# A change to a kernel

A Trainium2 kernel in raw Bass. Each change is traced through the code before it is run; then its result is given, and at the end why.

## The inputs

From the reference program:

~~~python
D_MODEL = 1024
BATCH = 1
SEQ = 256
DEPTH = 2
EPS = 1e-6
GRID_W = 64
D_MIX = D_MODEL
HEAD_DIM = 64
ATT_HEADS = (D_MIX // 2) // HEAD_DIM
ATT_KV_HEADS = 2
ATT_GROUP = ATT_HEADS // ATT_KV_HEADS
ATT_WIDTH = ATT_HEADS * HEAD_DIM
KV_WIDTH = ATT_KV_HEADS * HEAD_DIM
ATT_SCALE = HEAD_DIM ** -0.5
Q_BLOCK = 128
ROPE_THETA = 10000.0
ROPE_AXIS_DIM = HEAD_DIM // 2
HGRN_WIDTH = D_MIX // 4
HGRN_DK = 64
HGRN_DV = 64
HGRN_HEADS = HGRN_WIDTH // HGRN_DV
HGRN_CHUNK = 16
CONV_WIDTH = D_MIX - ATT_WIDTH - HGRN_WIDTH
CONV_KERNEL = 31
CONV_PAD = (CONV_KERNEL - 1) // 2
D_FF = 4 * D_MODEL
IN_COLS = ATT_WIDTH + 2 * KV_WIDTH + 5 * HGRN_WIDTH + 2 * CONV_WIDTH
N_A_LAYERS = DEPTH // 2
N_B_LAYERS = DEPTH - N_A_LAYERS
DN_ALPHA = (2.0 * DEPTH) ** 0.25
DN_BETA = (8.0 * DEPTH) ** -0.25
LN_EPS = 1e-5
HEAD_NORM_EPS = 1e-6
MIX_WIDTH = D_MODEL
MEM_LEN = 256
MEM_HEADS = 4
MEM_HEAD_DIM = D_MODEL // 16
MEM_WIDTH = MEM_HEADS * MEM_HEAD_DIM
GLA_HEADS = 4
GLA_GATE_RANK = 16
def setup_inputs(seed=0):
    out = dict(first_inputs(seed))
    for name, value in second_inputs(seed + 1).items():
        if name != "x":
            out[name + "_2"] = value
    return out
def setup_inputs(seed=0):
    import zlib
    import numpy as np
    out = dict(_drawn_inputs(seed))
    spreads = {}
    factors = {'q_norm': 5.952,
     'k_norm': 6.797,
     'conv_ln_b': 4.442,
     'a_b_gate_2': 8.0,
     'a_norm_g_2': 21.918}
    for name, (base, spread) in spreads.items():
        noise = np.random.default_rng([zlib.crc32(name.encode()), seed]).standard_normal(out[name].shape)
        drawn = base * np.exp(spread * noise) if base else spread * noise
        out[name] = jnp.asarray(drawn.astype(out[name].dtype))
    for name, factor in factors.items():
        out[name] = (out[name] * factor).astype(out[name].dtype)
    return out
~~~

## The kernel

This version passes the check below. Parts that the changes do not touch are left out, as marked.

~~~python
from contextlib import ExitStack
import numpy as np
import concourse.bass as bass
from concourse import mybir
F32 = mybir.dt.float32
BF16 = mybir.dt.bfloat16
F32R = mybir.dt.float32r
I32 = mybir.dt.int32
U32 = mybir.dt.uint32
ALU = mybir.AluOpType
ACT = mybir.ActivationFunctionType
AX = mybir.AxisListType
P = 128
TOK = 256
TT = TOK // P
D = 1024
KT = D // P
DEPTH = 2
HP = 2048
SLOTS = 4
HEAD = 64
# ... lines 22 to 31 left out
GLA_H, GLA_K, GLA_V, GLA_C = 4, 96, 192, 64
MEM_H = 4
# ... lines 34 to 42 left out
PAIRS = KEYS // 2
# ... lines 44 to 57 left out
N_MEM = 2 * DEPTH
N_IN, N_OUT, N_UP, N_DOWN = 10, 4, 16, 16
N_FIRST = N_IN + N_OUT + N_UP + N_DOWN
N_MIX2, N_WQ, N_DENSE, N_SHARED = [11, 10], 8, 2 * PAIRS, 6
N_SECOND = [m + N_OUT + N_WQ + N_DENSE for m in N_MIX2]
HP_FIRST = [N_MEM + l * N_FIRST for l in range(DEPTH)]
HP_SHARED = N_MEM + DEPTH * N_FIRST + N_SECOND[0]
HP_SECOND = [N_MEM + DEPTH * N_FIRST, HP_SHARED + N_SHARED]
# ... lines 66 to 90 left out
        self.eng, self.own, self.count = eng, own, {}
    def mark(self, ins, s=None, n=1):
        s = self.own if s is None else s
        self.count[s.name] = self.count.get(s.name, 0) + n
        ins.then_inc(s, n)
        return self.count[s.name]
    def step(self, ins, s=None):
        s = self.own if s is None else s
        self.eng.wait_ge(s, self.mark(ins, s))
def build(nc, stream, x_in, mem_in, const_in, par_in, lb_in, par2_in, wg2_in, mask_in, lev_in, rows_in, sk_in, out):
    ctx = ExitStack()
    with ctx:
        sems = {}
        def sem(name):
            if name not in sems:
                sems[name] = ctx.enter_context(nc.semaphore(name))
            return sems[name]
# ... lines 108 to 117 left out
        HI = [at(f"hi{i}", [P, HP], F32R) for i in range(SLOTS)]
        LO = [at(f"lo{i}", [P, HP], F32R) for i in range(SLOTS)]
        XH = at("xh", [P, KT, TOK], F32R)
        XL = at("xl", [P, KT, TOK], F32R)
        cst0 = cursor[0]
        CST = at("cst", [P, N_CONST])
        SMALL = at("small", [P, 112])
# ... lines 125 to 157 left out
        PM = at("pm", [P, 3, 2, TOK], off=r1)
# ... lines 159 to 172 left out
        def flat(t):
            return t.rearrange("p a b -> p (a b)")
# ... lines 175 to 178 left out
        MIX2 = at("mix2", [P, KT, TOK])
        KVL = at("kvl", [P, 1024])
        QM = at("qm", [P, 2, TOK])
        PM2 = at("pm2", [P, 2, 2, TOK])
        PT2 = at("pt2", [P, 2, 2, TOK])
        both = cursor[0]
        GO2 = at("go2", [P, TT, 768], off=both)
        GSQ = at("gsq", [P, GLA_V], off=both + 6144)
# ... lines 187 to 189 left out
        GR = at("gr", [P, TT, 768])
        LG = at("lg", [P, 4, TOK])
        KTD = at("ktd", [P, 4, TOK], off=cursor[0] - 4096)
        GO = at("go", [P, TT, 768], off=cursor[0] - 4096)
        RG = at("rg", [P, TT, 768], off=cursor[0] + 2048)
# ... lines 195 to 200 left out
        STA = at("sta", [P, 4, GLA_V])
# ... lines 202 to 254 left out
        AL = [at(f"al{i}", [P, 512], F32R) for i in range(2)]
        G = [at(f"g{i}", [P, STORES, GB, STORE]) for i in range(2)]
        assert cursor[0] <= end
        cursor[0] = hot0
        OB = [at(f"ob{i}", [P, UNIT, KEYS]) for i in range(HOT)]
        OA = [at(f"oa{i}", [P, UNIT, KEYS]) for i in range(HOT)]
        assert cursor[0] <= end
        tab = [nc.dram_tensor(f"gate_table{l}", [STORES, KEYS, KEYS * STORE], F32).ap() for l in range(DEPTH)]
        x_scr = nc.dram_tensor("x_scratch", [P, TT, D], F32).ap()
# ... lines 264 to 270 stand in the diff
        hi_ready, lo_ready, hp_used = sem("hi_ready"), sem("lo_ready"), sem("hp_used")
        read_out = [True] * N_HP
        for l in range(DEPTH):
            for i in range(N_DOWN - 4):
                read_out[HP_FIRST[l] + N_IN + N_OUT + N_UP + i] = False
            for i in range(N_DENSE):
                read_out[HP_DENSE[l] + i] = False
        def reads_before(i):
            return sum(read_out[j] for j in range(i % 4, i, 4))
        def evicted(eng, i, it=0):
            eng.wait_ge(bank_free[i % 4], reads_before(i) + 1 + it)
        block = ctx.enter_context(nc.Block())
        @block.sync
        def _(sp):
            sp.dma_start(X[:], mem_in.rearrange("(t p) d -> p t d", p=P)).then_inc(sem("mem_loaded"), 16)
            for i in range(SLOTS):
# ... lines 287 to 289 left out
            rounds = N_HP // SLOTS
            with sp.Fori(1, rounds) as g:
                for i in range(SLOTS):
                    sp.wait_ge(lo_ready, g * SLOTS + (i + 1 - SLOTS))
                    sp.dma_start(RAW[:, i, :], stream[g * SLOTS + i]).then_inc(raw_loaded[i], 16)
            for i in range(SLOTS * rounds, N_HP):
                sp.wait_ge(lo_ready, i + 1 - SLOTS)
                sp.dma_start(RAW[:, i % SLOTS, :], stream[i]).then_inc(raw_loaded[i % SLOTS], 16)
# ... lines 298 to 300 left out
        def eight_heads_act(act, a, l, extra, between):
            def exps(n):
# ... lines 303 to 307 left out
                for qt in range(2):
                    ins = act.activation(PM[:, n % 3, qt, :], SB[n % 3][:, 256 * qt:256 * qt + 256], ACT.Exp, scale=HEAD ** -0.5,
                                         bias=SMALL[:, c + 2 + qt:c + 3 + qt], accum_out=SMALL[:, c + 4 + qt:c + 5 + qt])
# ... lines 311 to 317 left out
            for n in range(8):
# ... lines 319 to 328 left out
                between(n)
            out_(7)
            act.wait_ge(sem("o_ready"), 8 * l + 8)
        def attention_act(act, a, g0, heads, scale, dst, part, PM=PM, PT=PT, between=lambda n: None, panel=lambda n: None):
            def tail(n):
# ... lines 334 to 336 left out
                panel(n + 1)
# ... lines 338 to 340 left out
            for n in range(heads):
# ... lines 342 to 346 left out
                for qt in range(2):
                    ins = act.activation(PM[:, g % 2, qt, :], M[g % 2][:, 256 * qt:256 * qt + 256], ACT.Exp,
                                         scale=scale, bias=SMALL[:, c + 2 + qt:c + 3 + qt], accum_out=SMALL[:, c + 4 + qt:c + 5 + qt])
                a.mark(ins, sem("exp_ready"))
                if n == 0:
                    panel(0)
                if n >= 1:
                    tail(n - 1)
                between(n)
# ... lines 356 to 358 left out
        def _(act):
            a = Steps(act, sem("act_step"))
            nxt = [0]
            def hi(i, it=0):
                act.wait_ge(raw_loaded[i % SLOTS], 16 * (i // SLOTS + 1) + it * 16)
                if i >= SLOTS:
                    act.wait_ge(hp_used, i + 1 - SLOTS + it * SLOTS)
                act.activation(HI[i % SLOTS][:], RAW[:, i % SLOTS, :], ACT.Copy).then_inc(hi_ready, 1)
            def hi_to(n):
                while nxt[0] < min(n, N_HP):
                    hi(nxt[0])
                    nxt[0] += 1
# ... lines 371 to 382 left out
            def sigmoid(t, signal):
                a.step(act.activation(t, t, ACT.Ln, bias=1.0))
                a.mark(act.activation(t, t, ACT.Exp, scale=-1.0), signal)
            def rms_rows(junk):
                for tt in range(TT):
                    a.step(act.activation(junk[:, tt, :], X[:, tt, :], ACT.Square, accum_out=SMALL[:, tt:tt + 1]))
                rstd(SMALL[:, 2:4], SMALL[:, 0:2], D, EPS, sem("row_rstd"))
# ... lines 390 to 395 left out
            a.step(act.activation(LBS[:, 0:8], LBS[:, 0:8], ACT.Exp), sem("lb_exp"))
# ... lines 397 to 400 left out
            for l in range(DEPTH):
# ... lines 402 to 404 left out
                for i in (2 * l, 2 * l + 1):
                    act.wait_ge(hp_used, i + 1)
                    act.activation(KVM[:, 512 * (i % 2):512 * (i % 2) + 512], PS[i % 4][:], ACT.Copy).then_inc(bank_free[i % 4], 1)
# ... lines 408 to 411 left out
            for l in range(DEPTH):
# ... lines 413 to 418 left out
                act.wait_ge(hp_used, h0)
# ... lines 420 to 422 left out
                def diags(n0, n1):
                    for n in range(n0, n1):
# ... lines 425 to 427 left out
                        a.mark(act.activation(DG[:, n % DIAGS, :], cst("ident"), ACT.Copy, scale=par(l, "cw", n)), sem("diag_ready"))
                def qk_rstd(j):
                    n = 512 if j < 2 else 256
                    act.wait_ge(sem("qss_done"), 3 * l + j + 1)
                    rstd(flat(QK3[:])[:, 512 * j:512 * j + n], M[2][:, 0:n], HEAD, EPS, sem("qrs_ready"))
                for u in range(N_IN):
                    hi_to(h0 + u + 4)
                    i = h0 + u
                    act.wait_ge(hp_used, i + 1)
# ... lines 437 to 447 left out
                    if u in (2, 3, 8):
                        evicted(act, i)
                        sigmoid(EG[:] if u == 8 else E[:, u - 2, :], sem("gates_ready"))
# ... lines 451 to 462 left out
                sigmoid(SCN[:], sem("scn_ready"))
                diags(taps[3], taps[4])
                act.wait_ge(sem("hss_done"), l + 1)
                rstd(TB[:], M[3][:], HEAD, EPS, sem("hrs_ready"))
# ... lines 467 to 469 left out
                def conv_silu(n):
                    if n == 4:
                        act.wait_ge(sem("cvar_done"), l + 1)
                        rstd(XX[:, 1, 0:256], PS[1][:, 256:512], 256, EPS, sem("crs_ready"))
                    elif n == 5:
                        act.wait_ge(sem("cy_ready"), l + 1)
                        a.step(act.activation(EG[:], AC[:], ACT.Exp, scale=-1.0))
                        sigmoid(EG[:], sem("ceg_ready"))
                    elif n == 6:
                        act.wait_ge(sem("mix_ready"), l + 1)
                        a.mark(act.activation(flat(XH[:, 4:8, :]), flat(MIXF[:, 4:8, :]), ACT.Copy), sem("mixh_ready"))
                eight_heads_act(act, a, l, more_diags, conv_silu)
                a.step(act.activation(flat(XH[:, 0:4, :]), flat(MIXF[:, 0:4, :]), ACT.Copy), sem("mixh_ready"))
                h1 = h0 + N_IN + N_OUT
                hi_to(h1 + 2)
                for u in range(4):
                    evicted(act, h1 - 4 + u)
                rms_rows(XS2)
                hi_to(h1 + 3)
                xh_evict(2 + 2 * l, lambda k: par(l, "norm_mlp", k))
                with act.Fori(0, N_UP // 4) as it:
                    for u in range(4):
                        hi(h1 + u + 3, it)
                        act.wait_ge(hp_used, h1 + u + 1 + it * 4)
                        act.wait_ge(sem("hid_ready"), 16 * l + u + 1 + it * 4)
                        act.activation(RB[:, u % 2, :], PS[(h1 + u) % 4][:], ACT.Relu).then_inc(bank_free[(h1 + u) % 4], 1)
                        evicted(act, h1 + u, it)
# ... lines 497 to 499 left out
                hi_to(h1 + N_UP + N_DOWN + 2)
            for l in range(DEPTH):
                s0 = HP_SECOND[l]
                act.wait_ge(sem("x_ready"), 2 * l + 1)
                act.wait_ge(hp_used, HP_SHARED if l > 0 else s0)
# ... lines 505 to 507 left out
                hi_to(HP_SHARED + 2 if l > 0 else s0 + 3)
                xh_evict(5 + 2 * l)
                if l > 0:
                    for u in range(N_SHARED):
                        hi_to(HP_SHARED + u + 4)
                        i = HP_SHARED + u
                        act.wait_ge(hp_used, i + 1)
                        b = PS[i % 4]
# ... lines 516 to 520 left out
                def mixing_panel(u):
                    hi_to(s0 + u + 4)
                    i = s0 + u
                    act.wait_ge(hp_used, i + 1)
                    b = PS[i % 4]
                    if l == 0 and u >= 5:
                        t, j = (GV, u - 5) if u < 8 else (GR, u - 8)
                        ins = act.activation(t[:, :, 256 * j:256 * j + 256], b[:].rearrange("p (t n) -> p t n", t=2), ACT.Copy)
                    else:
                        t = (QM if u == 4 else GQ[:, 2 * u:2 * u + 2, :] if u < 2 else GK[:, 2 * u - 4:2 * u - 2, :]) if l == 0 \
                            else QM if u == 0 else QD[:, 2 * u - 2:2 * u, :]
                        ins = act.activation(flat(t[:] if t is QM else t), b[:], ACT.Copy)
                    ins.then_inc(bank_free[i % 4], 1)
                k96 = slice(0, GLA_K)
                if l == 0:
                    for u in range(4):
                        mixing_panel(u)
                    act.wait_ge(sem("gpre_read"), 1)
                    act.wait_ge(sem("mix_loaded0"), 64)
                    for h in range(4):
                        ins = act.activation(EXA[k96, h, :], M[h // 2][k96, 256 * (h % 2):256 * (h % 2) + 256], ACT.Abs, bias=P2[k96, h:h + 1])
                    a.step(ins)
                    a.step(act.activation(flat(EXB[k96]), flat(EXA[k96]), ACT.Exp, scale=-1.0))
                    a.step(act.activation(flat(EXA[k96]), flat(EXB[k96]), ACT.Ln, bias=1.0), sem("lsig_ready"))
                    mixing_panel(4)
                    act.wait_ge(sem("cum_ready"), 1)
                    a.mark(act.activation(flat(EXA[k96]), flat(B[k96]), ACT.Exp, scale=1.0 / 16))
                    a.mark(act.activation(flat(EXB[k96]), flat(B[k96]), ACT.Exp, scale=-1.0 / 16))
                    a.mark(act.activation(flat(KE[k96]), flat(KE[k96]), ACT.Exp, scale=1.0 / 16))
                    a.step(act.activation(BL[k96], B[k96].rearrange("p h (n c) -> p (h n) c", c=GLA_C)[:, :, GLA_C - 1], ACT.Exp, scale=1.0 / 16), sem("gexp_ready"))
                    mixing_panel(5)
# ... lines 552 to 583 stand in the diff
                        if kt % 2 == 1:
                            a.mark(ins, sem("mix_high0"))
                else:
                    def slot_out(sl):
                        act.wait_ge(sem("dpt_done"), sl + 1)
                        a.mark(act.activation(flat(PTD[:]), M[2][:], ACT.Copy), sem("dpt_ready"))
                        if p1 + sl < N_MIX2[l]:
                            mixing_panel(p1 + sl)
                        act.wait_ge(sem("dpv_done"), sl + 1)
                        a.mark(act.activation(MIX2[:, sl, :], M[3][:, 0:256], ACT.Copy), sem("do_ready"))
                    for n in range(2 * SLOT_H):
                        act.wait_ge(sem("dnb_ready"), n + 1)
                        c = 48 + 2 * (n % 2)
                        a.mark(act.activation(S3[:, n % 2, :], S3[:, n % 2, :], ACT.Exp, scale=KEYS ** -0.5, bias=SMALL[:, c:c + 1],
                                              accum_out=SMALL[:, c + 1:c + 2]), sem("dexp_ready"))
# ... lines 599 to 601 left out
                    mix_high(0, SLOT_H - 1)
                    mix_high(6, 8)
                    slot_out(SLOT_H - 1)
                    act.wait_ge(sem("do_ready"), SLOT_H)
                    mix_high(SLOT_H - 1, SLOT_H)
                    hi_to(s0 + N_MIX2[l] + 3)
                w0 = s0 + N_MIX2[l] + N_OUT
                hi_to(w0 + 3)
                act.wait_ge(sem("ln_var"), 2 * l + 1)
                rstd(SMALL[:, 60:62], SMALL[:, 56:60].rearrange("p (t k) -> p t k", k=2)[:, :, 1], 1, LN_EPS, sem("ln_rstd"))
# ... lines 612 to 617 left out
                hi_to(w0 + 3)
                xh_evict(6 + 2 * l)
                for u in range(N_WQ):
                    hi_to(w0 + u + 4)
                    i = w0 + u
                    act.wait_ge(hp_used, i + 1)
                    act.activation(flat(QP[:, 2 * u:2 * u + 2, :]), PS[i % 4][:], ACT.Copy).then_inc(bank_free[i % 4], 1)
# ... lines 625 to 629 left out
                def gelu(s):
                    act.wait_ge(hp_used, d0 + u_at(s) + 1)
                    if s >= AHEAD:
                        act.wait_ge(sem("al_ready"), s00 + s - AHEAD + 1)
                    elif s == TABLE_END:
                        for i in range(2):
                            act.wait_ge(sem(f"table_stored{i}"), 16 * (STORES // 2) * (l + 1))
                    act.activation(H[:, s % AHEAD, :], PS[s % 4][:], ACT.Gelu).then_inc(sem("ge_ready"), 1)
                def act_high(s):
                    act.wait_ge(sem("a_ready"), s00 + s + 1)
                    if s >= 2:
                        act.wait_ge(hp_used, d0 + v_at(s - 2) + 1)
# ... lines 642 to 653 left out
                for s in range(AHEAD):
                    hi_to(d0 + s + 4)
                    for c in range(2):
                        for k in units_at(s, KT * c, KT * c + KT):
                            table_copy(k)
                    gelu(s)
                    if 1 <= s < 5:
                        side, tt = divmod(s - 1, 2)
                        act.wait_ge(sem("tf_ready"), l + 1)
                        a.mark(act.activation(TFX[:, side, PH * tt:PH * tt + PH, :, :],
                                              TF[:, tt].rearrange("p (h s) k -> p h s k", s=2)[:, :, side, :].unsqueeze(3).to_broadcast([P, PH, TOPK, TOPK]),
                                              ACT.Copy), sem("tfx_ready"))
                    if s == 6:
                        act.wait_ge(sem("gx_shifted"), l + 1)
                        a.step(act.activation(flat(GX[:]), flat(GX[:]), ACT.Exp), sem("gx_ready"))
# ... lines 669 to 690 left out
                rstd(SMALL[:, 60:62], SMALL[:, 56:60].rearrange("p (t k) -> p t k", k=2)[:, :, 1], 1, LN_EPS, sem("ln_rstd"))
        def eight_heads_dve(dve, v, l, between):
            scale = HEAD ** -0.5
            def head_max(n):
# ... lines 695 to 697 left out
                v.step(dve.tensor_scalar(SMALL[:, c + 2:c + 4], SMALL[:, c:c + 2], -scale, None, ALU.mult), sem("nb_ready"))
# ... lines 699 to 712 left out
        def attention_dve(dve, v, g0, heads, scale, PM=PM, between=lambda n: None):
            def head_max(n):
                g = g0 + n
                c = 16 + 8 * (g % 2)
                dve.wait_ge(sem("sc_done"), g + 1)
                v.step(dve.tensor_reduce(SMALL[:, c:c + 2], M[g % 2][:].rearrange("p (q k) -> p q k", q=2), AX.X, ALU.max))
                v.step(dve.tensor_scalar(SMALL[:, c + 2:c + 4], SMALL[:, c:c + 2], -scale, None, ALU.mult), sem("nb_ready"))
            def head_scale(n):
                g = g0 + n
                c = 16 + 8 * (g % 2)
                dve.wait_ge(sem("exp_ready"), g + 1)
                v.step(dve.reciprocal(SMALL[:, c + 6:c + 8], SMALL[:, c + 4:c + 6]))
                for qt in range(2):
                    ins = dve.tensor_scalar(PM[:, g % 2, qt, :], PM[:, g % 2, qt, :], SMALL[:, c + 6 + qt:c + 7 + qt], None, ALU.mult)
                v.step(ins, sem("sm_ready"))
            head_max(0)
            for n in range(heads):
                if n + 1 < heads:
                    head_max(n + 1)
                head_scale(n)
                between(n)
        @block.vector
        def _(dve):
            v = Steps(dve, sem("dve_step"))
            nxt = [0]
            def lo(i, it=0):
                dve.wait_ge(hi_ready, i + 1 + it * 4)
                dve.tensor_tensor(LO[i % SLOTS][:], RAW[:, i % SLOTS, :], HI[i % SLOTS][:].bitcast(F32), ALU.subtract).then_inc(lo_ready, 1)
            def lo_to(n):
                while nxt[0] < min(n, N_HP):
                    lo(nxt[0])
                    nxt[0] += 1
# ... lines 745 to 760 left out
            def residual(h):
                for u in range(4):
# ... lines 763 to 765 left out
                    dve.wait_ge(hp_used, h + 3 + n)
                    xv = X[:, tt, 512 * n:512 * n + 512]
                    dve.tensor_tensor(xv, xv, PS[(h + u) % 4][:], ALU.add).then_inc(bank_free[(h + u) % 4], 1)
# ... lines 769 to 789 left out
            for l in range(DEPTH):
# ... lines 791 to 796 left out
                for d in range(2):
# ... lines 798 to 803 left out
                    dve.wait_ge(sem("dve_step"), v.count["dve_step"])
# ... lines 805 to 812 left out
                def step(st):
                    dve.wait_ge(sem("hsc_done"), 2 * (STEPS * l + st + 1))
                    if st >= 2:
                        dve.wait_ge(sem("hval_done"), 2 * (STEPS * l + st - 1))
                    for j in range(2):
                        sc, ss = M[j][:], SS[:, st % 2, j, :]
                        if st == 0:
                            ins = dve.tensor_tensor(ss.rearrange("p (h i) -> p h i", i=P), sc.rearrange("p (h i) -> p h i", i=P),
                                                    cst("ident").unsqueeze(1).to_broadcast([P, 4, P]), ALU.mult)
                        elif st <= LEVELS:
                            ins = dve.tensor_tensor(ss.rearrange("p (d h i) -> p d h i", d=2, i=64), sc.rearrange("p (d h i) -> p d h i", d=2, i=64),
                                                    LEV[:, st - 1, :, :].unsqueeze(2).to_broadcast([P, 2, 4, 64]), ALU.mult)
                        else:
                            ins = dve.tensor_copy(ss, sc)
                        v.mark(ins, sem("hsm_ready"))
                    if not 1 <= st <= LEVELS:
                        return
                    n = st - 1
                    m, blocks = 1 << n, 2 * TOK >> st
                    for d in range(2):
                        tot = F[:, d, :] if n == 0 else TOT[(n - 1) % 2][:, d, 0:2 * TOK >> n]
                        tot = tot.rearrange("p (b s) -> p b s", s=2)
                        dve.wait_ge(sem("qs_ready"), 2 * ((LEVELS + 1) * l + n) + d + 1)
                        if st < LEVELS:
                            v.mark(dve.tensor_tensor(TOT[n % 2][:, d, 0:blocks], tot[:, :, 0], tot[:, :, 1], ALU.mult))
                        for t, side in ((KS, d), (QS, 1 - d)):
                            x = halves(t[:, d, :], m)[:, :, side, :]
                            ins = dve.tensor_tensor(x, x, tot[:, :, 1 - side].unsqueeze(2).to_broadcast([P, blocks, m]), ALU.mult)
                        v.mark(ins, sem("qs_ready"))
# ... lines 842 to 865 left out
                for j in range(3):
                    n = 2 if j < 2 else 1
                    dve.wait_ge(sem("rot_done"), 3 * l + j + 1)
                    v.step(dve.tensor_tensor(QK[:, 2 * j:2 * j + n, :], M[2][:, 0:256 * n].rearrange("p (a t) -> p a t", t=TOK),
                                             cst("sin").unsqueeze(1).to_broadcast([P, n, TOK]), ALU.mult), sem("rot_read"))
                dve.wait_ge(sem("dve_step"), v.count["dve_step"])
                v.step(dve.tensor_tensor(flat(QK[:]), flat(QK[:]), flat(QK3[:]), ALU.add), sem("qk_ready"))
                def mix_low(a, b, n):
                    dve.wait_ge(sem("mixh_ready"), n)
                    v.step(dve.tensor_tensor(flat(XL[:, a:b, :]), flat(MIXF[:, a:b, :]), flat(XH[:, a:b, :].bitcast(F32)), ALU.subtract), sem("mixl_ready"))
                def other_outputs(n):
# ... lines 877 to 884 left out
                    elif n == 2:
                        dve.wait_ge(sem("diag_used"), 2 * CONV_K * (l + 1))
                        for ct in range(2):
                            c = slice(256 * ct, 256 * ct + 256)
                            v.step(dve.tensor_scalar(AC[:, c], PS[1][:, c], par(l, "cb", ct), None, ALU.add), sem("cy0_ready"))
# ... lines 890 to 906 left out
                    elif n == 6:
                        dve.wait_ge(sem("ceg_ready"), l + 1)
                        v.step(dve.tensor_tensor(flat(MIXF[:, 6:8, :]), AC[:], EG[:], ALU.mult), sem("mix_ready"))
                    elif n == 7:
                        mix_low(4, 8, 2 * l + 1)
                lo_to(h0 + N_IN + N_OUT)
                eight_heads_dve(dve, v, l, other_outputs)
                mix_low(0, 4, 2 * l + 2)
# ... lines 915 to 918 left out
                lo_to(h1 + 3)
# ... lines 920 to 931 left out
                lo_to(h1 + N_UP + N_DOWN + 2)
                residual(h1 + N_UP + N_DOWN - 4)
            STATS = SMALL[:, 64:112].rearrange("p (t c k) -> p t c k", t=TT, k=6)
            def layer_norm(n, chunks):
                for tt in range(TT):
                    ins = dve.bn_aggr(SMALL[:, 56 + 2 * tt:58 + 2 * tt], STATS[:, tt, 0:chunks, :])
                v.step(ins, sem("ln_var"))
                for tt in range(TT):
                    ins = dve.scalar_tensor_tensor(out=X[:, tt, :], in0=X[:, tt, :], scalar=SMALL[:, 56 + 2 * tt:57 + 2 * tt], in1=ROWS[:, 0, :],
# ... lines 941 to 943 left out
                for tt in range(TT):
                    ins = dve.scalar_tensor_tensor(out=X[:, tt, :], in0=X[:, tt, :], scalar=SMALL[:, 60 + tt:61 + tt], in1=ROWS[:, 1, :],
# ... lines 946 to 961 left out
            k96 = slice(0, GLA_K)
            v.mark(dve.memset(SMALL[:, 43:44], 0.0), sem("x_ready"))
            for l in range(DEPTH):
                s0 = HP_SECOND[l]
                xl_evict(5 + 2 * l)
                lo_to(HP_SHARED + 2 if l > 0 else s0 + 3)
                if l == 0:
                    lo_to(s0 + 7)
# ... lines 970 to 974 left out
                    v.step(dve.tensor_copy(flat(SM[:]).rearrange("p (n c) -> p n c", c=GLA_C), cst("gscan").unsqueeze(1).to_broadcast([P, 16, GLA_C])))
# ... lines 976 to 978 left out
                    bc = B[k96].rearrange("p h (n c) -> p (h n) c", c=GLA_C)
                    v.step(dve.tensor_tensor(KE[k96].rearrange("p h (n c) -> p (h n) c", c=GLA_C),
                                             bc[:, :, GLA_C - 1].unsqueeze(2).to_broadcast([GLA_K, 16, GLA_C]), bc, ALU.subtract), sem("cum_ready"))
                    lo_to(s0 + 8)
                    dve.wait_ge(sem("gexp_ready"), 1)
                    v.mark(dve.tensor_tensor(flat(KE[k96]), flat(KE[k96]), flat(GK[k96]), ALU.mult))
                    v.mark(dve.tensor_tensor(flat(KTD[k96]), flat(EXB[k96]), flat(GK[k96]), ALU.mult))
                    v.step(dve.scalar_tensor_tensor(out=flat(QTD[k96]), in0=flat(GQ[k96]), scalar=GLA_K ** -0.5, in1=flat(EXA[k96]),
# ... lines 987 to 1004 stand in the diff
                            dve.wait_ge(sem("oc_done"), ch + 1)
                        for h in range(4):
                            u_ = UC[ch % 2][h // 2][k96, GLA_V * (h % 2):GLA_V * (h % 2) + GLA_V]
                            if ch == 0:
                                ins = dve.tensor_copy(STA[k96, h, :], u_)
                            else:
# ... lines 1011 to 1023 stand in the diff
                        dve.wait_ge(sem("dsc_done"), n + 1)
                        c = 48 + 2 * (n % 2)
                        for g in range(2):
                            w = slice(0, 512) if g == 0 else slice(512, 768)
                            ins = dve.tensor_tensor(S3[:, n % 2, w], M[g][:, 0:w.stop - w.start], DM[:, n % 2, w], ALU.add)
                        v.step(ins, sem("dsc_read"))
                        v.step(dve.tensor_reduce(SMALL[:, 52:53], S3[:, n % 2, :], AX.X, ALU.max))
                        v.step(dve.tensor_scalar(SMALL[:, c:c + 1], SMALL[:, 52:53], -KEYS ** -0.5, None, ALU.mult), sem("dnb_ready"))
                    def slot_sum(n):
# ... lines 1033 to 1037 left out
                        v.mark(dve.reciprocal(SMALL[:, 53:54], SMALL[:, c:c + 1]))
                        v.step(dve.tensor_tensor(S3[:, n % 2, 0:256], S3[:, n % 2, 0:256], S3[:, n % 2, 256:512], ALU.add))
                        v.step(dve.tensor_tensor(S3[:, n % 2, 0:256], S3[:, n % 2, 0:256], S3[:, n % 2, 512:768], ALU.add))
                        v.step(dve.tensor_scalar(o, S3[:, n % 2, 0:256], SMALL[:, 53:54], None, ALU.mult), sem("dsm_ready"))
                    lo_to(s0 + 9)
                    slot_max(0)
                    for n in range(2 * SLOT_H):
                        if n == 4:
                            lo_to(s0 + N_MIX2[l])
# ... lines 1047 to 1049 left out
                lo_to(s0 + N_MIX2[l] + 3)
                if l == 0:
                    for kt in range(6):
                        if kt % 2 == 0:
                            dve.wait_ge(sem("mix_high0"), kt // 2 + 2)
                        v.mark(dve.scalar_tensor_tensor(out=XL[:, kt, :], in0=M[kt // 2][:, 256 * (kt % 2):256 * (kt % 2) + 256], scalar=P2[:, 4 + kt:5 + kt],
                                                        in1=XH[:, kt, :].bitcast(F32), op0=ALU.mult, op1=ALU.subtract))
                else:
                    mix_low(0, SLOT_H - 1, 1)
                    mix_low(6, 8, 2)
                    mix_low(SLOT_H - 1, SLOT_H, 3)
                dve.wait_ge(sem("dve_step"), v.count["dve_step"])
                v.step(dve.memset(SMALL[:, 46:47], 0.0), sem("mix2l_ready"))
                w0 = s0 + N_MIX2[l] + N_OUT
                lo_to(w0)
                for u in range(4):
                    i = s0 + N_MIX2[l] + u
                    n, tt = divmod(u, 2)
                    if u >= 2:
                        lo_to(w0 + u - 1)
                    dve.wait_ge(hp_used, s0 + N_MIX2[l] + 3 + n)
                    xv = X[:, tt, 512 * n:512 * n + 512]
                    dve.scalar_tensor_tensor(out=xv, in0=xv, scalar=DN_ALPHA, in1=PS[i % 4][:], op0=ALU.mult, op1=ALU.add).then_inc(bank_free[i % 4], 1)
                    evicted(dve, i)
# ... lines 1074 to 1077 left out
                lo_to(w0 + 3)
                d0 = w0 + N_WQ
                if l == 0:
                    v.step(dve.tensor_copy(IOT[:], cst("iota")[:, 0:TOPK].unsqueeze(2).to_broadcast([P, TOPK, TOPK])))
# ... lines 1082 to 1087 left out
                for tt in range(TT):
                    two = TS[:, tt].rearrange("p (h s) k -> p h s k", s=2)
                    for a0, a1, b1, c0 in ((0, FULL, TOPK, 0), (FULL, TOPK, NARROW, FULL * TOPK)):
                        shape = [P, PH, a1 - a0, b1]
                        ins = dve.tensor_tensor(CD[:, tt, :, c0:c0 + (a1 - a0) * b1].rearrange("p h (i j) -> p h i j", j=b1),
                                                two[:, :, 0, a0:a1].unsqueeze(3).to_broadcast(shape),
                                                two[:, :, 1, 0:b1].unsqueeze(2).to_broadcast(shape), ALU.add)
# ... lines 1095 to 1097 left out
                v.step(dve.tensor_tensor(GX[:], BS[:], BS[:, :, 0:1].to_broadcast([P, TT * PH, TOPK]), ALU.subtract), sem("gx_shifted"))
                dve.wait_ge(lo_ready, d0 + POOL_LO)
                nxt[0] = d0 + POOL_LO
                lo_to(d0 + POOL_LO + 1)
# ... lines 1102 to 1127 left out
                v.step(dve.tensor_tensor(SEL[:, 2].rearrange("p t (h k) -> p (t h) k", k=TOPK), GX[:],
                                         GSUM[:].unsqueeze(2).to_broadcast([P, TT * PH, TOPK]), ALU.mult), sem("sel_ready"))
# ... lines 1130 to 1132 left out
                def one_hots(k):
# ... lines 1134 to 1137 left out
                    dve.tensor_tensor(oa[:], cst("iota").unsqueeze(1).to_broadcast([P, UNIT, KEYS]),
                                      PB[:, 0, t:t + UNIT].unsqueeze(2).to_broadcast([P, UNIT, KEYS]), ALU.is_equal).then_inc(sem("oa_ready"), 1)
# ... lines 1140 to 1177 left out
                for tt in range(TT):
                    for n in range(2):
                        xv = X[:, tt, 512 * n:512 * n + 512]
                        ins = dve.scalar_tensor_tensor(out=xv, in0=xv, scalar=DN_ALPHA, in1=M[2 * tt + n][:], op0=ALU.mult, op1=ALU.add)
                        count = v.mark(ins)
                for tt in range(TT):
                    for n in range(2):
                        dve.wait_ge(sem("dve_step"), count - 3 + 2 * tt + n)
# ... lines 1186 to 1188 left out
            v.step(dve.memset(SMALL[:, 45:46], 0.0), sem("x_final"))
        @block.gpsimd
        def _(pool):
            for l in range(DEPTH):
# ... lines 1193 to 1195 left out
                for i in range(w0 + 3, d0 + POOL_LO):
                    pool.wait_ge(hi_ready, i + 1)
                    pool.tensor_tensor(LO[i % SLOTS][:], RAW[:, i % SLOTS, :], HI[i % SLOTS][:].bitcast(F32), ALU.subtract).then_inc(lo_ready, 1)
# ... lines 1199 to 1206 left out
        def _(pe):
            def warm(n, bank):
                for _ in range(n):
                    pe.matmul(bank[:, 0:256], cst("ident"), CST[:, 0:256], start=True, stop=True)
# ... lines 1211 to 1219 left out
            def three(out_, ah, al, bh, bl, first, last, **kw):
                pe.matmul(out_, ah, bh, start=first, stop=False, **kw)
                pe.matmul(out_, ah, bl, start=False, stop=False, **kw)
                return pe.matmul(out_, al, bh, start=False, stop=last, **kw)
            def hp_wait(i, it=0, bank=True):
                pe.wait_ge(lo_ready, i + 1 + it * 4)
                if bank and reads_before(i) > 0:
                    pe.wait_ge(bank_free[i % 4], reads_before(i) + it)
            def half(i, modes, it=0, hh=XH, hl=XL, k0=0, first=True, last=True, between=lambda c: None, inst=None):
                hp_wait(i, it, first)
# ... lines 1230 to 1233 left out
                wh, wl = (t[s][:].rearrange("p (k n) -> p k n", k=KT) for t in (HI, LO))
# ... lines 1235 to 1254 left out
                ins.then_inc(hp_used, 1)
                between(1)
            def wide(i, i0, n, hh, hl, k0, first, last):
                pe.wait_ge(lo_ready, i + 1)
                wh, wl = (t[i % SLOTS][:].rearrange("p (k n) -> p k n", k=KT // 2) for t in (HI, LO))
# ... lines 1260 to 1266 left out
                ins.then_inc(hp_used, 1)
# ... lines 1268 to 1301 left out
            for l in range(DEPTH):
# ... lines 1303 to 1395 left out
                def scores(n):
                    part, g = slice(64 * (n // 4), 64 * (n // 4) + 64), 8 * l + n
# ... lines 1398 to 1415 left out
                for n in range(8):
# ... lines 1417 to 1425 left out
                    elif n == 2:
                        over_channels("cy0_ready", AC, 0, "csum_done")
                    elif n == 3:
# ... lines 1429 to 1432 left out
                    elif n == 1:
# ... lines 1434 to 1438 left out
                for u in range(N_OUT):
                    if u == 2:
                        pe.wait_ge(sem("mixl_ready"), 2 * l + 2)
                    wide(h0 + N_IN + u, h0 + N_IN, u % 2, XH, XL, 4 - 4 * (u // 2), u < 2, u >= 2)
# ... lines 1443 to 1451 left out
            k96 = slice(0, GLA_K)
            for l in range(DEPTH):
                s0 = HP_SECOND[l]
                transposes(5 + 2 * l, X, lambda: pe.wait_ge(sem("x_ready"), 2 * l + 1), 22 if l > 0 else 0, PS[3])
                warm(5, PS[3])
# ... lines 1457 to 1459 left out
                def mixing_panel(u):
                    half(s0 + u, "rr" if l == 0 and u >= 5 else "cc", inst=5 if l == 0 and u == 0 else None)
                if l == 0:
                    for u in range(4):
                        mixing_panel(u)
                    evicted(pe, s0)
                    pe.wait_ge(sem("mix_loaded0"), 64)
                    for h in range(4):
                        ins = pe.matmul(M[h // 2][k96, 256 * (h % 2):256 * (h % 2) + 256], WG2[96:112, GLA_K * h:GLA_K * h + GLA_K],
                                        GQ[96:112, 0, :], start=True, stop=True, tile_position=(96, 0))
                    ins.then_inc(sem("gpre_done"), 1)
                    mixing_panel(4)
                    mixing_panel(5)
                    pe.wait_ge(sem("lsig_ready"), 1)
                else:
                    mixing_panel(0)
# ... lines 1476 to 1490 stand in the diff
                            ins = pe.transpose(M[2 + tt][:, GLA_K * h:GLA_K * h + GLA_K], KE[k96, h, P * tt:P * tt + P], cst("ident")[k96, k96])
                    ins.then_inc(sem("ket_done"), 1)
                    for h in range(4):
                        for ch in range(4):
                            c = slice(GLA_C * ch, GLA_C * ch + GLA_C)
                            a_ = GLA_C * (2 * h + ch // 2)
                            ins = pe.matmul(M[0][64 * (ch % 2):64 * (ch % 2) + 64, a_:a_ + GLA_C], KTD[k96, h, c], QTD[k96, h, c], start=True, stop=True)
                    ins.then_inc(sem("gatt_done"), 1)
                    pe.wait_ge(sem("gattm_ready"), 1)
                    pe.wait_ge(sem("ker_ready"), 1)
                    def chunk_keys_values(ch):
                        r, tt = slice(64 * (ch % 2), 64 * (ch % 2) + 64), ch // 2
                        for h in range(4):
# ... lines 1504 to 1514 stand in the diff
                        for h in range(4):
                            o = M[2 + h // 2][r, GLA_V * (h % 2):GLA_V * (h % 2) + GLA_V]
                            ins = pe.matmul(o, ATT[r, 2 * h + tt, :], GV[r, tt, GLA_V * h:GLA_V * h + GLA_V], start=True, stop=(ch == 0))
# ... lines 1518 to 1527 stand in the diff
                            ins = pe.transpose(M[kt // 2][:, c:c + P], GO2[:, tt, P * kt:P * kt + P], cst("ident"))
                    ins.then_inc(sem("got_done"), 1)
                else:
                    def slot_scores(n):
                        if n >= 1:
                            pe.wait_ge(sem("dsc_read"), n)
                        sl, qt = divmod(n, 2)
                        evicted(pe, s0 + 1 + (GROUPS * sl + GROUPS - 1) // 2)
# ... lines 1536 to 1541 left out
                    for sl in range(SLOT_H):
# ... lines 1543 to 1552 left out
                        if p1 + sl < N_MIX2[l]:
                            mixing_panel(p1 + sl)
# ... lines 1555 to 1562 left out
                warm(7, M[3])
                pe.wait_ge(sem("mix2l_ready"), l + 1)
                for u in range(N_OUT):
                    wide(s0 + N_MIX2[l] + u, s0 + N_MIX2[l], u % 2, XH, XL, 4 * (u // 2), u < 2, u >= 2)
                w0 = s0 + N_MIX2[l] + N_OUT
                transposes(6 + 2 * l, X, lambda: pe.wait_ge(sem("x_ready"), 2 * l + 2), 22)
                def head_scores(h):
                    evicted(pe, w0 + h)
# ... lines 1571 to 1594 left out
                def expert_in(i, b, ready, it=0, between=lambda q: None):
# ... lines 1596 to 1598 left out
                    wh, wl = (t[(d0 + i) % SLOTS][:].rearrange("p (k n) -> p k n", k=KT) for t in (HI, LO))
                    for c in range(2):
                        n = slice(P * c, P * c + P)
                        for k in range(KT):
                            between(KT * c + k)
                            ins = three(b[:, 256 * c:256 * c + 256], wh[:, k, n], wl[:, k, n], XH[:, k, :], XL[:, k, :], k == 0, k == KT - 1)
                    ins.then_inc(hp_used, 1)
                def expert_out(i, s, it=0, per=8):
                    pe.wait_ge(lo_ready, d0 + i + 1 + it * per)
                    pe.wait_ge(sem("al_ready"), s00 + s + 1 + it * 4)
                    vh, vl = (t[(d0 + i) % SLOTS][:].rearrange("p (b n) -> p b n", b=2) for t in (HI, LO))
                    for bi in range(2):
                        for tt in range(TT):
                            for n in range(2):
                                c = slice(512 * n, 512 * n + 512)
                                m = slice(256 * bi + P * tt, 256 * bi + P * tt + P)
                                ins = three(M[2 * tt + n][:], AH[s % 2][:, m], AL[s % 2][:, m], vh[:, bi, c], vl[:, bi, c], False, False, skip_group_check=True)
                    ins.then_inc(hp_used, 1)
# ... lines 1617 to 1765 left out
~~~

## The check

Each version is built for the chip and then run in the instruction-level simulator with its race detector on. The run must end, and the outputs must be finite and agree with the reference within bounds. A version can fail by a data race, a semaphore race, a deadlock, NaN or inf, wrong values, a read of memory that it has not written, or a refusal by the build. The simulator fills memory that was never written with NaN and refuses most reads of bytes that still belong to an earlier tile.

## Change 1, to the kernel above

~~~diff
--- before.py
+++ after.py
@@ -264,7 +264,7 @@
         PS = [ctx.enter_context(nc.psum_tensor(f"lin{i}", [P, 512], F32)) for i in range(4)]
         M = [ctx.enter_context(nc.psum_tensor(f"m{i}", [P, 512], F32)) for i in range(4)]
         SB, TB2, OB2 = [M[0], M[1], PS[0]], [PS[2], PS[3]], [M[2], M[3]]
-        UC = [[M[0], M[1]], [PS[0], PS[1]]]
+        UC = [[M[0], M[1]], [PS[(HP_SECOND[0] + 7) % 4], PS[(HP_SECOND[0] + 8) % 4]]]
         mem_scr = nc.dram_tensor("mem_kv_scratch", [DEPTH, P, 1024], F32).ap()
         raw_loaded = [sem(f"raw_loaded{i}") for i in range(SLOTS)]
         bank_free = [sem(f"bank_free{i}") for i in range(4)]
@@ -552,32 +552,43 @@
                 else:
                     mixing_panel(0)
                 p0 = 6 if l == 0 else 1
+                def mem_panel(n):
+                    if n == 0 or n == 2:
+                        mixing_panel(6 + n // 2)
+                def gate_panel(j):
+                    mixing_panel(8 + j)
+                    evicted(act, s0 + 8 + j)
+                    c = slice(256 * j, 256 * j + 256)
+                    a.step(act.activation(RG[:, :, c], GR[:, :, c], ACT.Exp, scale=-1.0))
+                    a.step(act.activation(RG[:, :, c], RG[:, :, c], ACT.Ln, bias=1.0))
+                    a.mark(act.activation(RG[:, :, c], RG[:, :, c], ACT.Exp, scale=-1.0), sem("rsig_ready"))
                 attention_act(act, a, 16 + 4 * l, MEM_H, HEAD ** -0.5, lambda n: MIX2[64 * (n % 2):64 * (n % 2) + 64, 6 + n // 2, :],
                               lambda n: 64 * (n % 2), PM2, PT2,
-                              panel=lambda n: mixing_panel(p0 + n))
+                              panel=mem_panel if l == 0 else lambda n: mixing_panel(p0 + n))
                 p1 = p0 + MEM_H + 1
                 def mix_high(a0, a1):
                     a.mark(act.activation(flat(XH[:, a0:a1, :]), flat(MIX2[:, a0:a1, :]), ACT.Copy), sem(f"mix_high{l}"))
                 if l == 0:
-                    mix_high(6, 8)
-                    hi_to(s0 + N_MIX2[l] + 3)
                     act.wait_ge(sem("ket_done"), 1)
                     for tt in range(TT):
                         ins = act.activation(KER[:, tt, :], M[2 + tt][:, 0:384], ACT.Copy)
                     a.step(ins, sem("ker_ready"))
-                    a.step(act.activation(flat(RG[:]), flat(GR[:]), ACT.Exp, scale=-1.0))
-                    sigmoid(flat(RG[:]), sem("rsig_ready"))
                     for ch in range(4):
                         rows = slice(64 * (ch % 2), 64 * (ch % 2) + 64)
                         act.wait_ge(sem("oc_done"), ch + 1)
                         for j in range(2):
                             ins = act.activation(GO[rows, ch // 2, 384 * j:384 * j + 384], M[2 + j][rows, 0:384], ACT.Copy)
                         a.step(ins, sem("go_ready"))
+                        if ch < 2:
+                            gate_panel(ch)
                         for h in range(4):
                             c = 48 + 4 * (ch // 2) + h
                             ins = act.activation(GSQ[rows, :], GO[rows, ch // 2, GLA_V * h:GLA_V * h + GLA_V], ACT.Square, accum_out=SMALL[rows, c:c + 1])
                             a.step(ins)
                     rstd(SMALL[:, 48:56], SMALL[:, 48:56], GLA_V, EPS, sem("grs_ready"))
+                    gate_panel(2)
+                    mix_high(6, 8)
+                    hi_to(s0 + N_MIX2[l] + 3)
                     act.wait_ge(sem("got_done"), 1)
                     for kt in range(6):
                         ins = act.activation(XH[:, kt, :], M[kt // 2][:, 256 * (kt % 2):256 * (kt % 2) + 256], ACT.Copy, scale=P2[:, 4 + kt:5 + kt])
@@ -987,18 +998,20 @@
                                                     op0=ALU.mult, op1=ALU.mult), sem("gqk_ready"))
                 p0 = s0 + (6 if l == 0 else 1)
                 lo_to(p0 + 3)
-                attention_dve(dve, v, 16 + 4 * l, MEM_H, HEAD ** -0.5, PM2, between=lambda n: lo_to(p0 + 4 + n))
+                attention_dve(dve, v, 16 + 4 * l, MEM_H, HEAD ** -0.5, PM2, between=lambda n: lo_to(min(p0 + 4 + n, s0 + N_MIX2[l]) if l == 0 else p0 + 4 + n))
                 def mix_low(a, b, n):
                     dve.wait_ge(sem(f"mix_high{l}"), n)
                     v.mark(dve.tensor_tensor(flat(XL[:, a:b, :]), flat(MIX2[:, a:b, :]), flat(XH[:, a:b, :].bitcast(F32)), ALU.subtract))
                 if l == 0:
-                    lo_to(s0 + N_MIX2[l])
-                    mix_low(6, 8, 1)
                     dve.wait_ge(sem("gatt_done"), 1)
                     cm = cst("causal").unsqueeze(1).to_broadcast([P, 8, GLA_C])
                     v.step(dve.scalar_tensor_tensor(out=ATT[:], in0=cm, scalar=3.0e38, in1=M[0][:].rearrange("p (a c) -> p a c", c=GLA_C),
                                                     op0=ALU.mult, op1=ALU.min))
                     v.step(dve.scalar_tensor_tensor(out=ATT[:], in0=cm, scalar=-3.0e38, in1=ATT[:], op0=ALU.mult, op1=ALU.max), sem("gattm_ready"))
+                    def gate(j):
+                        dve.wait_ge(sem("rsig_ready"), j + 1)
+                        c = slice(256 * j, 256 * j + 256)
+                        v.mark(dve.tensor_tensor(RG[:, :, c], RG[:, :, c], GR[:, :, c], ALU.mult))
                     for ch in range(3):
                         dve.wait_ge(sem("uc_done"), ch + 1)
                         if ch > 0:
@@ -1011,13 +1024,19 @@
                                 ins = dve.scalar_tensor_tensor(out=STA[k96, h, :], in0=STA[k96, h, :], scalar=BL[k96, 4 * h + ch:4 * h + ch + 1],
                                                                in1=u_, op0=ALU.mult, op1=ALU.add)
                         v.step(ins, sem("sta_ready"))
-                    dve.wait_ge(sem("rsig_ready"), 1)
-                    v.step(dve.tensor_tensor(flat(RG[:]), flat(RG[:]), flat(GR[:]), ALU.mult))
+                        if ch > 0:
+                            gate(ch - 1)
+                            lo_to(s0 + N_MIX2[l] + ch)
                     dve.wait_ge(sem("go_ready"), 4)
-                    v.step(dve.tensor_tensor(flat(GO2[:]), flat(GO[:]), flat(RG[:]), ALU.mult))
                     dve.wait_ge(sem("grs_ready"), 1)
-                    go = GO2[:].rearrange("p t (h c) -> p (t h) c", h=4)
-                    v.step(dve.tensor_tensor(go, go, SMALL[:, 48:56].unsqueeze(2).to_broadcast([P, 8, GLA_V]), ALU.mult), sem("gon_ready"))
+                    v.mark(dve.tensor_tensor(GO2[:].rearrange("p t (h c) -> p (t h) c", h=4), GO[:].rearrange("p t (h c) -> p (t h) c", h=4),
+                                             SMALL[:, 48:56].unsqueeze(2).to_broadcast([P, 8, GLA_V]), ALU.mult))
+                    for c in (slice(0, 512), slice(512, 768)):
+                        if c.start > 0:
+                            gate(2)
+                        dve.wait_ge(sem("dve_step"), v.count["dve_step"])
+                        v.step(dve.tensor_tensor(GO2[:, :, c], GO2[:, :, c], RG[:, :, c], ALU.mult), sem("gon_ready"))
+                    mix_low(6, 8, 1)
                 else:
                     dve.wait_ge(sem("mix_loaded1"), 48)
                     def slot_max(n):
@@ -1476,15 +1495,30 @@
                     pe.wait_ge(sem("mix_loaded1"), 48)
                 evicted(pe, s0 + (4 if l == 0 else 0))
                 p0 = 6 if l == 0 else 1
+                def row_half(u, tt):
+                    i = s0 + u
+                    if tt == 0:
+                        hp_wait(i)
+                    wh, wl = (t[i % SLOTS][:].rearrange("p (k n) -> p k n", k=KT) for t in (HI, LO))
+                    for k in range(KT):
+                        ins = three(PS[i % 4][:, 256 * tt:256 * tt + 256], XH[:, k, P * tt:P * tt + P], XL[:, k, P * tt:P * tt + P],
+                                    wh[:, k, :], wl[:, k, :], k == 0, k == KT - 1)
+                    if tt == 1:
+                        ins.then_inc(hp_used, 1)
+                def mem_panel(n):
+                    if n == 0:
+                        mixing_panel(6)
+                    elif n < 3:
+                        row_half(7, n - 1)
                 attention_pe(16 + 4 * l, MEM_H, lambda n: QM[64 * (n % 2):64 * (n % 2) + 64, n // 2, :],
                              lambda n: KVL[64 * (n % 2):64 * (n % 2) + 64, 256 * (n // 2):256 * (n // 2) + 256],
                              lambda n, kt: KVL[:, 512 + 256 * kt + 64 * n:512 + 256 * kt + 64 * n + 64], lambda n: 64 * (n % 2), PM2, PT2,
-                             panel=lambda n: mixing_panel(p0 + n))
+                             panel=mem_panel if l == 0 else lambda n: mixing_panel(p0 + n))
                 p1 = p0 + MEM_H + 1
                 pe.wait_ge(sem("o_ready"), 16 + MEM_H * (l + 1))
                 if l == 0:
-                    for u in range(4):
-                        evicted(pe, s0 + N_MIX2[l] - 4 + u)
+                    for u in range(4, 8):
+                        evicted(pe, s0 + u)
                     pe.wait_ge(sem("gqk_ready"), 1)
                     for tt in range(TT):
                         for h in range(4):
@@ -1504,11 +1538,8 @@
                             ins = pe.matmul(UC[ch % 2][h // 2][k96, GLA_V * (h % 2):GLA_V * (h % 2) + GLA_V], KER[r, tt, GLA_K * h:GLA_K * h + GLA_K],
                                             GV[r, tt, GLA_V * h:GLA_V * h + GLA_V], start=True, stop=True)
                         ins.then_inc(sem("uc_done"), 1)
-                    chunk_keys_values(0)
-                    for ch in range(4):
+                    def chunk_out(ch):
                         r, tt = slice(64 * (ch % 2), 64 * (ch % 2) + 64), ch // 2
-                        if ch == 0:
-                            chunk_keys_values(1)
                         if ch >= 1:
                             pe.wait_ge(sem("sta_ready"), ch)
                             pe.wait_ge(sem("go_ready"), ch)
@@ -1518,10 +1549,22 @@
                             if ch > 0:
                                 ins = pe.matmul(o, QTD[k96, h, GLA_C * ch:GLA_C * ch + GLA_C], STA[k96, h, :], start=False, stop=True)
                         ins.then_inc(sem("oc_done"), 1)
-                        if ch == 1:
-                            chunk_keys_values(2)
-                    warm(11, M[0])
-                    pe.wait_ge(sem("gon_ready"), 1)
+                    chunk_keys_values(0)
+                    row_half(8, 0)
+                    chunk_out(0)
+                    row_half(8, 1)
+                    row_half(9, 0)
+                    evicted(pe, s0 + 8)
+                    chunk_keys_values(1)
+                    chunk_out(1)
+                    row_half(9, 1)
+                    chunk_keys_values(2)
+                    chunk_out(2)
+                    row_half(10, 0)
+                    chunk_out(3)
+                    row_half(10, 1)
+                    warm(4, M[0])
+                    pe.wait_ge(sem("gon_ready"), 2)
                     for kt in range(6):
                         for tt in range(TT):
                             c = 256 * (kt % 2) + P * tt
~~~

### Trace

1. Hunks, in the diff's order.
 - `UC[1]` moves to `PS[(HP_SECOND[0]+7)%4]` and `PS[(HP_SECOND[0]+8)%4]`.
 - ACT: in layer 0 only panels 6 and 7 stay inside the memory attention. Panels 8 to 10 go to `gate_panel(j)`, which also forms the gate in RG column blocks of 256 and marks `rsig_ready` three times. `mix_high(6, 8)` and `hi_to(s0+14)` move after `gate_panel(2)`.
 - DVE: `lo_to` is capped at s0+11 in attention. `gate(j)` is split in three, GO2 is scaled by rstd first and by RG afterwards, `gon_ready` reaches 2, and `mix_low(6, 8, 1)` moves to the end.
 - PE: `row_half(u, tt)` splits panels 7 to 10 into halves, spread over attention and the chunks. `evicted` covers panels 4 to 7, then 8.

2. Numbers. N_MEM = 4 and N_FIRST = 46, so s0 = 4 + 92 = 96, a multiple of 4. Panel u lies in bank u%4: 7 in PS[3], 8 in PS[0], 9 in PS[1], 10 in PS[2]. `UC[1]` is [PS[3], PS[0]].

3. Does `row_half` compute what "rr" gave? Each slot holds [P, 8, 256]; the output is `PS[i%4][:, 256*tt:256*tt+256]`, 128 token partitions by 256 columns. ACT reads it with `rearrange("p (t n) -> p t n", t=2)`, which matches. Eight k steps start at k == 0 and stop at k == 7. The second half's start clears the bank's written-bits, not its data, as the Trainium skill's PSUM page states, and the first half has already stopped. The interleaved chunk matmuls go to other banks (M, or PS[0] and PS[3] after eviction), so no open group loses its bits.

4. Memory attention, slot supply. PE panel(0) is `mixing_panel(6)`; panel(1) and panel(2) are halves of 7. Panel 7 needs lo_ready 104; DVE ran `lo_to(p0+3)` = s0+9 = 105 beforehand. ACT `mem_panel(2)` calls `mixing_panel(7)` and waits hp_used 104, given at PE panel(2), the same index on both sides. PE n = 3, 4 and ACT n = 1, 3, 4 do nothing.

5. Can DVE stick there? between(0) makes lo(105), whose hi comes from ACT `mixing_panel(6)` in panel(0). between(1) makes lo(106), whose hi now comes from `hi_to(s0+11)` in ACT panel(2), within tail(1), after exp(2). exp(2) needs head_max(2), which DVE issues before head_scale(1) and so before between(1). tail(1) needs head 1 scaled, also done by then. hi(106) waits hp_used 103, from PE panel(0). Lines 334 to 346 and PE's attention body are left out, but every printed DVE product that ACT needs precedes the wait. between(2) and between(3) are capped at 107 and add nothing.

6. PE after attention. It waits o_ready and evictions of 4 to 7, covering panel 7's GV columns and PS[3]. It transposes KE, forms ATT in M[0], and waits gattm_ready and ker_ready; DVE and ACT now reach those without first needing panels 8 to 10.

7. Chunks by hand.
 - PE: kv(0) gives uc_done 1; half 8.0 into PS[0], where hp_wait requires panel 4 evicted; out(0) gives oc_done 1; half 8.1 gives hp_used 105; half 9.0 goes to PS[1], lo_ready 106 being met in attention. Then `evicted(pe, s0 + 8)`.
 - ACT: oc_done 1, go_ready 1, `gate_panel(0)`: hi(107) waits hp_used 104, then hp_used 105, then it reads PS[0]. This releases PE.
 - PE: kv(1) into PS[3] and PS[0] gives uc_done 2; out(1) needs sta_ready 1 and go_ready 1, both available.
 - DVE ch = 1 waits uc_done 2 and oc_done 2, gives sta_ready 2, then gate(0) needs rsig 1, then lo(107) needs the hi already issued.

8. Middle and last trips. Half 9.1 gives hp_used 106. kv(2) rewrites M[0] and M[1]; the DVE reads of chunk 0 ended before sta_ready 1, waited in out(1). out(2) waits sta_ready 2 and go_ready 2. ACT `gate_panel(1)` needs hp_used 106 and hi(108) needs hp_used 105: met. DVE ch = 2 waits oc_done 3, marks sta_ready 3, then gate(1) and lo(108). PE half 10.0 needs lo_ready 107: met. out(3) waits sta_ready 3 and go_ready 3. Half 10.1 gives hp_used 107. `gate_panel(2)` waits exactly that, and hi(109) needs hp_used 106. The loop of waits is open everywhere.

9. Bank collisions. The PSUM page warns that two engines on one bank and quadrant collide. While DVE reads PS[3] and PS[0], PE writes PS[1], M and PS[2]; ACT reads PS[1] for panel 9, after hp_used 106, when PE has left it. The next PE writes to PS[3] and PS[0] are the output panels, behind `mix2l_ready`, a later DVE instruction after waited steps. `warm(4, M[0])` follows out(3), hence sta_ready 3, which covers DVE's last M[0] read. The transposes into M[2] wait gon_ready 2, which follows go_ready 4.

10. XH and XL lifetime. The late halves read all eight k planes. The first overwrite is `mix_high(6, 8)`, now after `gate_panel(2)`, hence after hp_used 107. The XL overwrite waits mix_high0 at 1. That mark remains the first, so `kt // 2 + 2` still counts correctly.

11. RG, GR and aliases. RG starts at cursor+2048, where GO (6144 bytes from cursor-4096) ends, so they do not overlap. Lines 195 to 200 are left out, so what else lies under RG is unseen; RG is now written later than before, after oc_done 1, and QTD and KER, live then, were live across the old write too. In `gate_panel`, `evicted(act, s0 + 8 + j)` orders the GR write before the Exp, and two `a.step` calls order Exp, Ln, Exp. DVE's gate(j) waits rsig j+1 and touches only its columns, while ACT fills other columns.

12. DVE tail. `v.mark` of the rstd product is followed by a wait on the full dve_step count before the RG product, also covering gate(0) and gate(1), which hold columns 0 to 511. Then gate(2) is marked and waited for columns 512 to 767. Does gon_ready stop short? Two steps give 2, and PE waits 2. The result is GO times rstd times gate, reordered only. All operands are SBUF, shapes [P, 2, n] or [P, 8, 192], legal on VectorE.

13. Layer 1 keeps `lambda n: mixing_panel(p0 + n)` and its old `lo_to`.

14. Weighing. No printed line leaves an unordered access or a closed cycle of waits. The riskiest new access is kv(1) writing PS[0] just after panel 8 used it, closed by `evicted(pe, s0 + 8)`. Next is the XH overwrite, closed by `gate_panel(2)` waiting hp_used 107. The forecast is a pass, with residual doubt in the unseen attention body and aliases.

Verdict before the run: it passes the check (chance of passing: 85 in 100).

### Result

The version passed the check. It also gave the right result on a Trainium2 chip.

## Why change 1 passed

A near version deadlocked:

~~~text
DeadlockException: Deadlock detected!
simulate(): machine quiescent with 14 timeline(s) still parked — deadlock:
  Core 0: PE waits for DVE, DVE waits for ACT, ACT waits for PE.
  The program has branches, so an instruction said to be still to come may never run.
  Core 0: PE is stuck at I-12360 (EventSemaphore, just before kernel.py:1304): sm_ready (Sem204) is 19 and must be >= 20. DVE I-4823 (TensorScalarPtr, kernel.py:737) would add 1, but comes 3 instructions after I-4818, where DVE is stuck; 4 more instructions would add t
~~~

From that version to this one:

~~~diff
--- before.py
+++ after.py
@@ -570,5 +570,4 @@
                     a.mark(act.activation(flat(XH[:, a0:a1, :]), flat(MIX2[:, a0:a1, :]), ACT.Copy), sem(f"mix_high{l}"))
                 if l == 0:
-                    mix_high(6, 8)
                     act.wait_ge(sem("ket_done"), 1)
                     for tt in range(TT):
@@ -589,4 +588,5 @@
                     rstd(SMALL[:, 48:56], SMALL[:, 48:56], GLA_V, EPS, sem("grs_ready"))
                     gate_panel(2)
+                    mix_high(6, 8)
                     hi_to(s0 + N_MIX2[l] + 3)
                     act.wait_ge(sem("got_done"), 1)
@@ -999,10 +999,9 @@
                 p0 = s0 + (6 if l == 0 else 1)
                 lo_to(p0 + 3)
-                attention_dve(dve, v, 16 + 4 * l, MEM_H, HEAD ** -0.5, PM2, between=lambda n: lo_to(min(p0 + 4 + n, s0 + 12) if l == 0 else p0 + 4 + n))
+                attention_dve(dve, v, 16 + 4 * l, MEM_H, HEAD ** -0.5, PM2, between=lambda n: lo_to(min(p0 + 4 + n, s0 + N_MIX2[l]) if l == 0 else p0 + 4 + n))
                 def mix_low(a, b, n):
                     dve.wait_ge(sem(f"mix_high{l}"), n)
                     v.mark(dve.tensor_tensor(flat(XL[:, a:b, :]), flat(MIX2[:, a:b, :]), flat(XH[:, a:b, :].bitcast(F32)), ALU.subtract))
                 if l == 0:
-                    mix_low(6, 8, 1)
                     dve.wait_ge(sem("gatt_done"), 1)
                     cm = cst("causal").unsqueeze(1).to_broadcast([P, 8, GLA_C])
@@ -1028,4 +1027,5 @@
                         if ch > 0:
                             gate(ch - 1)
+                            lo_to(s0 + N_MIX2[l] + ch)
                     dve.wait_ge(sem("go_ready"), 4)
                     dve.wait_ge(sem("grs_ready"), 1)
@@ -1037,4 +1037,5 @@
                         dve.wait_ge(sem("dve_step"), v.count["dve_step"])
                         v.step(dve.tensor_tensor(GO2[:, :, c], GO2[:, :, c], RG[:, :, c], ALU.mult), sem("gon_ready"))
+                    mix_low(6, 8, 1)
                 else:
                     dve.wait_ge(sem("mix_loaded1"), 48)
~~~

The easiest place to break was the cap on DVE's work inside the memory attention: `lo_to(min(p0 + 4 + n, s0 + N_MIX2[l]) ...)`. With s0 = 96 it stops at 107, so the last low part made there is lo(106). ACT's last panel there, `mixing_panel(7)`, calls `hi_to(s0 + u + 4)` and makes its hi.

The near version capped at `s0 + 12`. Then `between(2)` reached lo(107). Its hi comes only from `gate_panel(0)`, which ACT issues after the attention and after PE's oc_done. DVE issues `between(2)` before `head_scale(3)`, so head 3's sm_ready never came. Layer 0 starts at g = 16, so that head makes the count 20, matching "sm_ready (Sem204) is 19 and must be >= 20". I-4823, three instructions after I-4818 where DVE is stuck, is likely head 3's scaling. The message gives the ring: PE waits for DVE, DVE for ACT, ACT for PE.

The passing version makes lo(107) and lo(108) by `lo_to(s0 + N_MIX2[l] + ch)`, after `gate(ch - 1)`, whose rsig_ready wait follows the ACT call that made each hi. The deciding rule is from the code: a wait on an in-order stream must not precede work that its producer needs.

The trace in hindsight. The forecast was right. Step 5 decided it: it checked each `between` against ACT's hi calls and found that between(2) and between(3) "are capped at 107 and add nothing", which is exactly what the near version lacked. Steps 7 and 8 then placed lo(107) and lo(108) behind their hi. One detail of step 9 is off: PE writes PS[2] only after out(2) has waited for sta_ready 2, so not while DVE reads PS[3] and PS[0]; this only makes the order safer. Step 5 leaned on left-out lines of ACT's tail and of PE's attention body, and step 11 on left-out lines around RG. The result settles both doubts for this program in the simulator, and the chip run gave the right result.

To carry over. When panels are moved out of a loop shared by several engines, recount for each trip the last hi the producer issues before it next depends on this engine, and check that the consumer's `lo_to` bound does not pass it.
